# A change to a kernel

A Trainium2 kernel in raw Bass. Each change is traced through the code before it is run; then its result is given, and at the end why.

## The inputs

From the reference program:

~~~python
D_MODEL = 2048
BATCH = 1
SEQ = 1024
DEPTH = 2
CHUNK = 64
Q_BLOCK = 128
N_A_LAYERS = DEPTH // 2
N_B_LAYERS = DEPTH - N_A_LAYERS
MLA_HEADS = 16
MLA_NOPE = 128
MLA_ROPE = 64
MLA_V = 128
Q_RANK = 512
KV_RANK = 512
MLA_WIDTH = MLA_HEADS * MLA_V
MLA_IN = Q_RANK + KV_RANK + MLA_ROPE + MLA_WIDTH
ROPE_THETA = 10000.0
SW_HEADS = 32
SW_KV_HEADS = 4
SW_HEAD_DIM = 64
SW_WIDTH = SW_HEADS * SW_HEAD_DIM
WINDOW = 128
WIN_CHUNKS = WINDOW // CHUNK
ALIBI_MAX_EXP = 8.0
EPS = 1e-6
NEG = -1e30
kernel_name = "yoco_mla_swa_sink_hybrid"
_drawn_inputs = setup_inputs
def setup_inputs(seed: int = 0) -> dict:
    key = jax.random.key(seed)
    ks = jax.random.split(key, 24)
    f32 = jnp.float32
    def w(k, shape, fan_in):
        return jax.random.normal(k, shape, f32) * (fan_in ** -0.5)
    def gain(k, shape):
        return 1.0 + 0.02 * jax.random.normal(k, shape, f32)
    nA, nB = N_A_LAYERS, N_B_LAYERS
    return {
        "x": jax.random.normal(ks[0], (BATCH, SEQ, D_MODEL), f32),
        "a_norm_g": gain(ks[1], (nA, D_MODEL)),
        "a_w_in": w(ks[2], (nA, D_MODEL, MLA_IN), D_MODEL),
        "a_q_norm_g": gain(ks[3], (nA, Q_RANK)),
        "a_w_uq": w(ks[4], (nA, Q_RANK, MLA_HEADS * (MLA_NOPE + MLA_ROPE)), Q_RANK),
        "a_kv_norm_g": gain(ks[5], (nA, KV_RANK)),
        "a_w_ukv": w(ks[6], (nA, KV_RANK, MLA_HEADS * (MLA_NOPE + MLA_V)), KV_RANK),
        "a_qn_g": gain(ks[7], (nA, MLA_NOPE)),
        "a_qr_g": gain(ks[8], (nA, MLA_ROPE)),
        "a_kn_g": gain(ks[9], (nA, MLA_NOPE)),
        "a_kr_g": gain(ks[10], (nA, MLA_ROPE)),
        "a_w_o": w(ks[11], (nA, MLA_WIDTH, D_MODEL), MLA_WIDTH),
        "kv_norm_g": gain(ks[12], (D_MODEL,)),
        "w_kv": w(ks[13], (D_MODEL, 2 * SW_KV_HEADS * SW_HEAD_DIM), D_MODEL),
        "k_norm_g": gain(ks[14], (SW_HEAD_DIM,)),
        "b_norm_g": gain(ks[15], (nB, D_MODEL)),
        "b_w_in": w(ks[16], (nB, D_MODEL, 2 * SW_WIDTH), D_MODEL),
        "b_q_norm_g": gain(ks[17], (nB, SW_HEAD_DIM)),
        "b_sinks": 0.5 * jax.random.normal(ks[18], (nB, SW_HEADS), f32),
        "b_w_o": w(ks[19], (nB, SW_WIDTH, D_MODEL), SW_WIDTH),
    }
def setup_inputs(seed=0):
    import zlib
    import numpy as np
    out = dict(_drawn_inputs(seed))
    spreads = {}
    factors = {'a_norm_g': 8.0,
     'a_q_norm_g': 8.0,
     'a_kv_norm_g': 8.0,
     'a_qn_g': 8.0,
     'a_qr_g': 8.0,
     'a_kn_g': 8.0,
     'a_kr_g': 8.0,
     'kv_norm_g': 8.0,
     'k_norm_g': 8.0,
     'b_norm_g': 8.0,
     'b_q_norm_g': 8.0,
     'b_sinks': 5.718}
    for name, (base, spread) in spreads.items():
        noise = np.random.default_rng([zlib.crc32(name.encode()), seed]).standard_normal(out[name].shape)
        drawn = base * np.exp(spread * noise) if base else spread * noise
        out[name] = __import__('jax').numpy.asarray(drawn.astype(out[name].dtype))
    for name, factor in factors.items():
        out[name] = (out[name] * factor).astype(out[name].dtype)
    return out
~~~

## The kernel

This version passes the check below. Parts that the changes do not touch are left out, as marked.

~~~python
from contextlib import ExitStack
import concourse.bass as bass
from concourse import mybir
F32 = mybir.dt.float32
F32R = mybir.dt.float32r
ALU = mybir.AluOpType
ACT = mybir.ActivationFunctionType
AX = mybir.AxisListType
P = 128
D = 2048
TOK = 1024
NT = TOK // P
BANK = 512
# ... lines 14 to 16 left out
HEADS, NOPE, ROPE, VDIM = 16, 128, 64, 128
QW = NOPE + ROPE
KVW = NOPE + VDIM
GATE_COL = 2 * RANK + ROPE
SCALE_A = float(QW) ** -0.5
SWH, SWKV, SWD, CHUNK = 32, 4, 64, 64
# ... lines 23 to 28 left out
SUB = BANK // P
# ... lines 30 to 40 left out
        after = (runs[n + 1], 0, first + count) if n + 1 < len(runs) else None
# ... lines 42 to 49 left out
class Projection:
# ... lines 51 to 55 left out
    def build(self, nc):
        self.nc = nc
        kt, runs = self.KT, self.runs
        with ExitStack() as ctx:
# ... lines 60 to 67 left out
            banks = self.banks = ctx.enter_context(nc.psum_tensor(f"{self.name}_banks", [P, NT, BANK], F32))
# ... lines 69 to 77 left out
            bank_free = self.bank_free = sem("bank_free")
            out_stored = self.out_stored = sem("out_stored")
# ... lines 80 to 106 left out
            def _(act):
# ... lines 108 to 112 left out
                def split(run, i, j, k):
# ... lines 114 to 122 left out
                    nc.scalar.activation(w_hi[:, r, 0:w], w_raw[:, r, 0:w], ACT.Copy,
                                         scale=1.0 if gain is None else gain[:, k:k + 1])\
# ... lines 125 to 141 left out
            def _(dve):
# ... lines 143 to 148 left out
                def split(run, i, j, k):
                    w, r, gain = run["width"], k % RING, run["gain"]
                    raw, hi, lo = w_raw[:, r, 0:w], w_hi[:, r, 0:w].bitcast(F32), w_lo[:, r, 0:w]
                    dve.wait_ge(hi_made, j * kt + (k + 1))
                    if gain is None:
                        nc.vector.tensor_tensor(lo, raw, hi, ALU.subtract).then_inc(lo_made, 1)
# ... lines 155 to 173 left out
            def _(pool):
                pool.sem_inc(lo_made, RING)
                pool.sem_inc(used, RING)
                pool.sem_inc(bank_free, NT)
                pool.sem_inc(bank_full, NT)
                pool.sem_inc(out_stored, 16)
# ... lines 180 to 184 left out
            def _(pe):
                def slab(run, j):
                    w, base = run["width"], run.get("base", 0)
                    fills = 2 if run.get("swap") and w < P else NT
                    for k in range(kt):
# ... lines 190 to 193 left out
                        for t in range(fills):
                            if k == 0:
                                pe.wait_ge(bank_free, j * NT + (t + 1))
# ... lines 197 to 245 left out
    def sp_last(self, sp):
        sp.wait_ge(self.out_stored, 16 * (sum(run["count"] for run in self.runs) + 1))
class SquareSums:
    def __init__(self, projection, sb, sem, name, sums):
        self.p, self.name = projection, name
        self.total = [sb(f"{name}_total{n}", [P, TOK]) for n in range(sums)]
        self.squared = sem(f"{name}_squared")
        self.added = sem(f"{name}_added")
# ... lines 254 to 261 stand in the diff
    def clear(self, pool, ones):
        for n, total in enumerate(self.total):
            p = self.p.nc.gpsimd.memset(total[:, :], 0.0)
            p.then_inc(self.summed, 1)
# ... lines 266 to 268 left out
    def add(self, pool, j, n):
        for f in range(SUB):
            pool.wait_ge(self.squared, j * SUB + (f + 1))
            pool.wait_ge(self.added, j * SUB + (f + 2))
            self.p.nc.gpsimd.tensor_tensor(self.total[n][:, :], self.total[n][:, :],
                                           self.p.left_raw[:, f % 2, :], ALU.add).then_inc(self.added, 1)
    def over_partitions(self, pe, ones, slab_count, bank):
        pe.wait_ge(self.added, slab_count * SUB + 2)
# ... lines 277 to 283 left out
class PieceNorm:
# ... lines 285 to 292 left out
    def norm_squares(self, act, j, source, squares):
        act.wait_ge(self.bank_free, j * NT + 2 * NT)
# ... lines 295 to 316 left out
class Rotation:
# ... lines 318 to 328 left out
    def make_tables(self, pool, gain, scale):
        nc, half = self.nc, ROPE // 2
# ... lines 331 to 333 left out
        for tile, cols, by in ((self.cos, slice(0, ROPE), over(0, ROPE)), (self.sin, slice(0, half), over(half, ROPE)),
                               (self.sin, slice(half, ROPE), over(0, half))):
            nc.gpsimd.tensor_tensor(tile[:, :, cols], tile[:, :, cols], by, ALU.mult).then_inc(self.table_steps, 1)
        pool.wait_ge(self.table_steps, 3)
        for tile in (self.cos, self.sin):
            nc.gpsimd.tensor_scalar(tile[:, :, :], tile[:, :, :], scale, None, ALU.mult).then_inc(self.table_steps, 1)
        pool.wait_ge(self.table_steps, 5)
    def rotate(self, pool, m, source, target, heads):
        nc, half = self.nc, ROPE // 2
        lower, upper = slice(0, half), slice(half, ROPE)
        for h in range(heads):
            cos, sin, x, to, cross = self.cos, self.sin, source[:, :, h, :], target[:, :, h, :], self.cross[:, :, h, :]
            nc.gpsimd.tensor_tensor(to, x, cos[:, :, :], ALU.mult).then_inc(self.products, 1)
# ... lines 347 to 354 left out
class InProjectionA(Projection, PieceNorm, Rotation):
    name = "in_a"
    def __init__(self, io, keep):
# ... lines 358 to 361 left out
        self.runs = [
            dict(kind="c", width=BANK, count=1, weight=part(0, BANK), gain=gain, swap=True, waits_left=True),
# ... lines 364 to 424 left out
    def act_bank(self, act, run, i, j, t):
# ... lines 426 to 439 left out
        else:
            nc.scalar.activation(self.out[:, t, :], self.banks[:, t, :], ACT.Silu,
                                 scale=self.keep["x_factor"][:, t:t + 1]).then_inc(self.bank_free, 1)
# ... lines 443 to 448 left out
    def pe_end(self, pe, run, j):
        if run["kind"] == "k_r":
            pe.wait_ge(self.params_loaded, 16 * (len(self.keep["params"]) - 1))
            pe.wait_ge(self.bank_free, j * NT + NT + 2)
            for t in range(NT):
                last = self.nc.tensor.transpose(self.banks[:, 2, t * ROPE:(t + 1) * ROPE],
# ... lines 455 to 483 left out
    def sp_end(self, sp, run, i, j):
        io = self.io
        sp.wait_ge(self.bank_free, j * NT + 2 * NT)
        if run["kind"] == "c":
            dst, src = features_first(io["c_t"])[:, SUB * j:SUB * j + SUB, :], \
                self.out[:, :, :].rearrange("p (f n) c -> p f (n c)", n=2)
        elif run["kind"] == "k_r":
            sp.wait_ge(self.rotated, 2)
            for half in range(2):
                last = sp.dma_start(tokens_first(io["side_a"])[:, :, half * ROPE:(half + 1) * ROPE], self.key[:, :, 0, :])
                last.then_inc(self.key_stored if half else self.out_stored, 16)
            return
        else:
            dst, src = tokens_first(io["side_a"])[:, :, bass.ds(i * BANK + 2 * ROPE, BANK)], self.out[:, :, :]
# ... lines 498 to 524 left out
class HeadProjectionA(Projection, PieceNorm, Rotation):
# ... lines 526 to 529 left out
    def __init__(self, io, keep):
        self.io, self.keep = io, keep
        def run(kind, first, count, **more):
            w = io["a_w_uq"] if kind == "q" else io["a_w_ukv"]
            width = 2 * QW if kind == "q" else 2 * KVW
# ... lines 535 to 546 left out
        self.normed = sb("normed", [P, NT, BANK])
# ... lines 548 to 557 left out
    def heads_of(self, buffer, kind):
        width = 2 * QW if kind == "q" else 2 * KVW
        return buffer[:, :, 0:width].rearrange("p t (h c) -> p t h c", h=2)
    def sets(self, kind):
        source, squares, normed = (self.heads_of(x, kind) for x in (self.out, self.squares, self.normed))
        half = 2 * NT
# ... lines 564 to 568 left out
        for n in range(2):
            tiles = slice(n * NT // 2, (n + 1) * NT // 2)
# ... lines 571 to 574 left out
    def act_bank(self, act, run, i, j, t):
# ... lines 576 to 582 left out
        self.nc.scalar.activation(self.out[:, t, 0:w], self.banks[:, t, 0:w], ACT.Copy,
                                  scale=self.keep["c_factor"][:, column:column + 1]).then_inc(self.bank_free, 1)
    def act_end(self, act, run, i, j):
        kind = run["kind"]
        columns = slice(0, QW if kind == "q" else NOPE)
# ... lines 588 to 596 left out
    def scale(self, dve, kind, j):
# ... lines 598 to 610 left out
    def store(self, sp, kind, m, j):
        if kind == "q":
            sp.wait_ge(self.rotated, j * 2 + 3)
            dst = tokens_first(self.io["q_a"])[:, :, bass.ds(m * (2 * QW), 2 * QW)]
            for half in (1, 0):
                tiles = slice(half * NT // 2, (half + 1) * NT // 2)
                sp.dma_start(dst[:, tiles, :], self.normed[:, tiles, 0:2 * QW]).then_inc(self.out_stored, 16)
        else:
            sp.wait_ge(self.scaled, j * 2 + 3)
            dst = self.kv_columns(m)
# ... lines 621 to 639 left out
class OutProjection(Projection):
# ... lines 641 to 657 left out
    def rows(self, dram, j):
# ... lines 659 to 682 left out
    def sp_end(self, sp, run, i, j):
        for half in range(2):
            sp.wait_ge(self.bank_free, j * NT + (half + 1) * NT // 2 + NT)
            sp.dma_start(self.rows(self.result, j)[:, half * SUB // 2:(half + 1) * SUB // 2, :],
                         self.out[:, half * NT // 2:(half + 1) * NT // 2, :].rearrange("p (f n) c -> p f (n c)", n=2))\
              .then_inc(self.out_stored, 16)
    def sp_last(self, sp):
        sp.wait_ge(self.out_stored, 32 * (D // BANK) + 16)
    def pe_last(self, pe):
        if self.factor is not None:
            for half in range(2):
                pe.wait_ge(self.x_sums.added, D // BANK * SUB + 2)
# ... lines 695 to 697 left out
    def dve_last(self, dve):
# ... lines 699 to 701 left out
        rows = self.rows_factor
        for to, sums in ((self.root[:, :], self.banks[:, 0, 0:NT]),
                         (rows[:, :].rearrange("p (n c) -> p n c", n=2), self.banks[:, 1:3, :])):
            self.nc.vector.tensor_scalar(to, sums, 1.0 / D, EPS, ALU.mult, ALU.add).then_inc(self.mean_made, 1)
        dve.wait_ge(self.root_made, 2)
        self.nc.vector.reciprocal(self.factor[:, :], self.root[:, :]).then_inc(self.mean_made, 1)
        self.nc.vector.reciprocal(rows[:, :], rows[:, :]).then_inc(self.mean_made, 1)
# ... lines 709 to 713 left out
class InProjectionB(Projection, PieceNorm):
# ... lines 715 to 728 left out
        self.normed = sb("normed", [P, NT, BANK])
# ... lines 730 to 732 left out
    def dve_bank(self, dve, run, i, j, t):
        if run["kind"] == "gate":
            if t == 0:
                dve.wait_ge(self.out_stored, j * 32 + 16)
            dve.wait_ge(self.bank_full, j * NT + (t + 1 + NT))
            self.nc.vector.tensor_tensor(self.out[:, t, :], self.banks[:, t, :],
                                         self.keep["x2_rows"][:, t % 2 * BANK:(t % 2 + 1) * BANK], ALU.mult)\
                .then_inc(self.bank_free, 1)
    def act_bank(self, act, run, i, j, t):
        if run["kind"] == "gate":
            return
        if t == 0:
            act.wait_ge(self.out_stored, j * 32 + 16)
        act.wait_ge(self.bank_full, j * NT + (t + 1 + NT))
        self.nc.scalar.activation(self.out[:, t, :], self.banks[:, t, :], ACT.Copy,
                                  scale=self.keep["x2_factor"][:, t:t + 1]).then_inc(self.bank_free, 1)
    def act_end(self, act, run, i, j):
        if run["kind"] != "gate":
            self.norm_squares(act, j, self.out[:, :, :], self.normed[:, :, :])
        else:
            for half in range(2):
                act.wait_ge(self.bank_free, j * NT + (half + 1) * NT // 2 + NT)
# ... lines 755 to 765 left out
    def sets(self):
        sets = []
        heads = BANK // SWD
        for n in range(2):
            tiles = slice(n * NT // 2, (n + 1) * NT // 2)
            source, squares = (x[:, tiles, :].rearrange("p t (h c) -> p (t h) c", c=SWD) for x in (self.out, self.normed))
# ... lines 772 to 774 left out
    def sp_beside(self, sp, run, i, j, k):
        before = run.get("before")
        if not before or k != self.FINISH + 1:
            return
        half, dst = BANK // 2, tokens_first(self.io["proj_b"])
        if before == "kv":
            sp.wait_ge(self.bank_free, j * NT + NT)
            sp.dma_start(dst[:, :, half:BANK], self.out[:, :, half:BANK]).then_inc(self.v_stored, 16)
# ... lines 783 to 794 stand in the diff
        m = i + run.get("first", 0)
        rows = features_first(self.io["gate_b_t"])[:, bass.ds(m * SUB, SUB), :]
        for half in range(2):
            sp.wait_ge(self.gated, m * 2 + (half + 1))
            sp.dma_start(rows[:, half * SUB // 2:(half + 1) * SUB // 2, :],
                         self.out[:, half * NT // 2:(half + 1) * NT // 2, :].rearrange("p (f n) c -> p f (n c)", n=2))\
              .then_inc(self.out_stored, 16)
    def sp_last(self, sp):
        sp.wait_ge(self.out_stored, 32 * (sum(run["count"] for run in self.runs)) + 16)
class LatentAttention:
    PREPS = 6
    def __init__(self, io, keep):
        self.io, self.keep = io, keep
    def build(self, nc):
        io, keep = self.io, self.keep
        with ExitStack() as ctx:
            sb = lambda n, s, d=F32: ctx.enter_context(nc.sbuf_tensor(f"mla_{n}", s, d))
            ps = lambda n, s: ctx.enter_context(nc.psum_tensor(f"mla_{n}", s, F32))
            sem = lambda n: nc.alloc_semaphore(f"mla_{n}")
            ident = keep["ident"]
# ... lines 815 to 824 left out
            kr_hi, kr_lo = sb("kr_hi", [P, TOK], F32R), sb("kr_lo", [P, TOK], F32R)
# ... lines 826 to 836 left out
            turned = [ps(f"turned{n}", [P, BANK]) for n in range(2)]
            out = ps("out", [P, BANK])
            turn = ps("turn", [P, BANK])
# ... lines 840 to 844 left out
            turn_hi = sem("turn_hi")
            turn_free = sem("turn_free")
# ... lines 847 to 859 left out
            stored = sem("stored")
            block = ctx.enter_context(nc.Block())
            KEY_USES = 2
            def prep_use(h, u):
# ... lines 864 to 869 stand in the diff
                if isinstance(h, int) and h == HEADS - 1:
                    return prep_use(HEADS, 0) + 2 + half
                if isinstance(h, int) and h == HEADS - 2:
                    return prep_use(HEADS, 0) + half
                return h * NT + (KEY_USES + 2 * self.PREPS + half + self.PREPS)
# ... lines 875 to 884 left out
            def step(h, b, t, lag):
                if t >= lag:
                    return None if known(h, HEADS) else (h, b, t - lag)
                return None if known(h, 0) else (h - 1, 1 - b, NT + t - lag)
            known = lambda h, n: isinstance(h, int) and h == n
            wide = lambda t: t >= SUB
            @block.sync
            def _(sp):
                def load_raw(h, b):
                    q = tokens_first(io["q_a"])
                    sp.dma_start(q_raw[b][:, :, 0:QW], q[:, :, bass.ds(h * QW, QW)]).then_inc(raw_loaded[b], 16)
                    sp.dma_start(q_raw[b][:, :, QW:], q[:, :, bass.ds(h * QW + NOPE, ROPE)]).then_inc(raw_loaded[b], 16)
# ... lines 897 to 901 left out
                sp.dma_start(k_r_raw, tokens_first(io["side_a"])[:, :, 0:2 * ROPE]).then_inc(k_r_loaded, 16)
                load_raw(0, 0)
                load_gate(0, 0)
                sp.wait_ge(turn_free, KEY_USES + 1)
                load_raw(1, 1)
                def body(h, b):
                    if not known(h, HEADS - 1):
                        if not known(h, 0):
                            sp.wait_ge(gated, h * NT + 2)
                        load_gate(h + 1, 1 - b)
                    if not (isinstance(h, int) and h >= HEADS - 2):
                        sp.wait_ge(turn_free, prep_use(h, self.PREPS - 1) + 2)
                        sp.wait_ge(v_split, h + 1)
                        load_raw(h + 2, b)
                    if not known(h, 0):
                        sp.wait_ge(turn_free, output_use(h - 1, 1) + 2)
                        sp.dma_start(io["o_a_t"][bass.ds((h - 1) * VDIM, VDIM), :], og_t[:, :]).then_inc(stored, 16)
                head_loop(sp, body)
                h = HEADS - 1
                sp.wait_ge(turn_free, output_use(h, 1) + 2)
                sp.dma_start(io["o_a_t"][h * VDIM:(h + 1) * VDIM, :], og_t[:, :]).then_inc(stored, 16)
                sp.wait_ge(stored, 16 * HEADS + 16)
# ... lines 924 to 932 stand in the diff
                        pe.wait_ge(raw_loaded[b], (h - b) * 24 + 48)
                    tiles = range(u % 2 * SUB, u % 2 * SUB + SUB)
                    raw = kv_raw[b] if u >= 4 else q_raw[b]
                    first = NOPE if u in (2, 3) else 0
                    turn_four(prep_use(h, u), [raw[:, t, first:first + P] for t in tiles])
                def score(h, b, t):
                    if t == 0:
                        pe.wait_ge(turn_free, prep_use(h, self.PREPS - 1) + 2)
                    pe.wait_ge(exped, h * NT + (t + 1))
                    rows = slice(t * P, t * P + P)
                    for first in range(0, (t + 1) * P, BANK):
                        end = min(first + BANK, (t + 1) * P)
                        c = slice(first, end)
                        to = scores[t % 2][:, c]
                        nc.tensor.matmul(to, qn_hi[b][:, rows], kn_hi[b][:, c], start=True, stop=False)
                        nc.tensor.matmul(to, qn_hi[b][:, rows], kn_lo[b][:, c], start=False, stop=False)
                        nc.tensor.matmul(to, qn_lo[b][:, rows], kn_hi[b][:, c], start=False, stop=False)
                        nc.tensor.matmul(to, qr[b][:, rows], kr_hi[:, c], start=False, stop=False)
                        final = end == (t + 1) * P
                        last = nc.tensor.matmul(to, qr[b][:, rows], kr_lo[:, c], start=False, stop=not final)
                        if final:
                            last = nc.tensor.matmul(scores[t % 2][:, end - CHUNK:end], edge[:, 0, :],
                                                    edge[:, 1, 0:CHUNK], start=False, stop=True)
                    last.then_inc(scored, 1)
                def turn_probs(h, t):
                    pe.wait_ge(exped, h * NT + (t + 3))
                    for n in range(2 if wide(t) else 1):
                        pe.wait_ge(p_free[n], h * NT + (t + 1) if n == 0 else h * SUB + (t - SUB + 1))
                        for m in range(n * SUB, min(n * SUB + SUB, t + 1)):
                            last = nc.tensor.transpose(turned[n][:, (m - n * SUB) * P:(m - n * SUB + 1) * P],
                                                       probs[t % 4][:, m * P:(m + 1) * P], ident[:, :])
                        last.then_inc(p_full[n], 1)
                def weigh(h, b, t):
# ... lines 966 to 968 left out
                    for m in range(t + 1):
                        if m == 0:
                            pe.wait_ge(p_free[0], h * NT + (t + 2))
                        if m == SUB:
                            pe.wait_ge(p_free[1], h * SUB + (t - SUB + 2))
# ... lines 974 to 976 left out
                        last = nc.tensor.matmul(out[:, 0:VDIM], pt_lo[t % 2][:, m, :], v[b][:, m, 0, :],
                                                start=False, stop=m == t, skip_group_check=True)
                    last.then_inc(summed, 1)
                def turn_output(h, b, half):
                    pe.wait_ge(gated, h * NT + (half * SUB + SUB + 2))
# ... lines 982 to 988 left out
                def slot(h, b, t):
# ... lines 990 to 996 left out
                    if t < self.PREPS:
                        if not (known(h, HEADS - 1) or known(h, HEADS)):
                            prepare(h + 1, 1 - b, t)
                    elif not known(h, 0):
                        turn_output(h - 1, 1 - b, t - self.PREPS)
# ... lines 1002 to 1007 left out
                head_loop(pe, body, after)
                for half in range(2):
                    turn_output(HEADS - 1, 1, half)
            @block.scalar
# ... lines 1012 to 1018 stand in the diff
                    split_hi(prep_use(h, u), prep_hi(h, u), to[:, cols], scale)
                def exp(h, t):
                    act.wait_ge(maxed, h * NT + (t + 1))
# ... lines 1022 to 1024 left out
                def split_probs(h, t):
                    act.wait_ge(summed, h * NT + (t + 1))
                    for n in range(2 if wide(t) else 1):
                        tiles = slice(n * SUB, min(n * SUB + SUB, t + 1))
                        act.wait_ge(p_full[n], h * NT + (t + 1) if n == 0 else h * SUB + (t - SUB + 1))
                        w = (tiles.stop - tiles.start) * P
                        nc.scalar.activation(pt_hi[t % 2][:, tiles, :].rearrange("p a c -> p (a c)"),
                                             turned[n][:, 0:w], ACT.Copy).then_inc(p_hi[n], 1)
                def take_second(h, t):
                    act.wait_ge(summed, h * NT + (t + 3))
                    act.wait_ge(inverted, h * NT + (t + 1))
                    nc.scalar.activation(second[t % 2][:, :], out[:, VDIM:2 * VDIM], ACT.Copy,
                                         scale=inverse[:, t:t + 1]).then_inc(second_taken, 1)
                act.wait_ge(gain_made, 1)
                for half in range(KEY_USES):
                    split_hi(half, half, kr_hi[:, half * BANK:(half + 1) * BANK], 1.0)
                for u in range(self.PREPS):
                    prepare(0, 0, u)
                def slot(h, b, t):
# ... lines 1044 to 1046 left out
                    if not known(h, HEADS):
# ... lines 1048 to 1051 left out
                    if t < self.PREPS and not (known(h, HEADS - 1) or known(h, HEADS)):
# ... lines 1053 to 1055 left out
                        slot(h, b, t)
                def after(h, b):
                    for t in range(3):
                        slot(h, b, t)
# ... lines 1060 to 1066 stand in the diff
                    else:
                        nc.vector.scalar_tensor_tensor(out=to, in0=turn[rows, :], scalar=scale, in1=hi, op0=ALU.mult,
                                                       op1=ALU.subtract).then_inc(turn_free, 1)
                def prepare(h, b, u):
# ... lines 1071 to 1080 stand in the diff
                                            negate=True).then_inc(maxed, 1)
                def split_probs(h, t):
                    dve.wait_ge(exped, h * NT + (t + 3))
                    nc.vector.reciprocal(inverse[:, t:t + 1], row_sum[:, t:t + 1]).then_inc(inverted, 1)
                    for n in range(2 if wide(t) else 1):
                        tiles = slice(n * SUB, min(n * SUB + SUB, t + 1))
                        w = (tiles.stop - tiles.start) * P
                        dve.wait_ge(p_hi[n], h * NT + (t + 1) if n == 0 else h * SUB + (t - SUB + 1))
                        flat = lambda x: x[:, tiles, :].rearrange("p a c -> p (a c)")
                        nc.vector.tensor_tensor(flat(pt_lo[t % 2]), turned[n][:, 0:w], flat(pt_hi[t % 2]).bitcast(F32),
# ... lines 1091 to 1097 left out
                def take_turned(h, half):
                    if half == 0:
                        dve.wait_ge(stored, h * 16 + 16)
                    dve.wait_ge(turn_full, output_use(h, half) + 1)
                    nc.vector.tensor_copy(og_t[:, half * BANK:(half + 1) * BANK], turn[:, :]).then_inc(turn_free, 1)
                nc.vector.tensor_scalar(q_gain_scaled[:, :], q_gain[:, :], SCALE_A, None, ALU.mult).then_inc(gain_made, 1)
# ... lines 1104 to 1110 stand in the diff
                    if not known(h, HEADS):
                        find_max(h, t)
                    if step(h, b, t, 2):
                        at, _, tile = step(h, b, t, 2)
# ... lines 1115 to 1118 left out
                    if t < self.PREPS:
                        if not (known(h, HEADS - 1) or known(h, HEADS)):
                            prepare(h + 1, 1 - b, t)
                    elif not known(h, 0):
                        take_turned(h - 1, t - self.PREPS)
# ... lines 1124 to 1133 left out
            def _(pool):
# ... lines 1135 to 1141 left out
                def split_v(h, b):
# ... lines 1143 to 1145 left out
                    raw = kv_raw[b][:, :, NOPE:KVW]
                    nc.gpsimd.tensor_tensor(v[b][:, :, 0, :], raw, ones[:, :].unsqueeze(1).to_broadcast([P, NT, VDIM]), ALU.mult).then_inc(v_hi_made, 1)
# ... lines 1148 to 1167 left out
class WindowAttention:
    GROUPS = SWH // 4
    KEYS = P + CHUNK
    PREPS = 6
    def __init__(self, io, keep):
        self.io, self.keep = io, keep
    def build(self, nc):
        io, keep = self.io, self.keep
        with ExitStack() as ctx:
            sb = lambda n, s, d=F32: ctx.enter_context(nc.sbuf_tensor(f"swa_{n}", s, d))
            ps = lambda n, s: ctx.enter_context(nc.psum_tensor(f"swa_{n}", s, F32))
            sem = lambda n: nc.alloc_semaphore(f"swa_{n}")
            ident = keep["ident"]
# ... lines 1181 to 1183 left out
            W, PREPS = self.KEYS, self.PREPS
# ... lines 1185 to 1211 left out
            turned = ps("turned", [P, BANK])
            side_turned = ps("side_turned", [P, BANK])
            turn = ps("turn", [P, BANK])
# ... lines 1215 to 1222 left out
            turn_hi = sem("turn_hi")
            turn_free = sem("turn_free")
# ... lines 1225 to 1237 left out
            side_free = sem("side_free")
# ... lines 1239 to 1245 left out
            SIDES = NT - 1
            LAST = self.GROUPS - 1
            known = lambda h, n: isinstance(h, int) and h == n
            def step(h, b, t, lag):
# ... lines 1250 to 1255 stand in the diff
                        slot(h, b, t)
                body(0, 0)
                with eng.Fori(0, (self.GROUPS - 2) // 2) as i:
                    body(i * 2 + 1, 1)
# ... lines 1260 to 1264 left out
            def _(sp):
                def load_raw(h, kv):
                    sp.dma_start(q_raw[:, :, :], tokens_first(io["proj_b"])[:, :, bass.ds(h * (4 * SWD) + BANK, 4 * SWD)])\
                      .then_inc(raw_loaded, 16)
                    keys = io["proj_b"][:, bass.ds(kv * SWD, SWD)]
                    for half in two:
                        sp.dma_start(k_raw[:, :, half * SWD:(half + 1) * SWD], tokens_first(keys)).then_inc(raw_loaded, 16)
                def load_values(kv):
                    values = io["proj_b"][:, bass.ds(kv * SWD + SWKV * SWD, SWD)]
                    sp.dma_start(v_raw[:, :, :], tokens_first(values)).then_inc(v_loaded, 16)
                    before = values[CHUNK:TOK - CHUNK, :].rearrange("(t p) w -> p t w", p=P)[0:CHUNK, :, :]
                    for rows in (slice(0, CHUNK), slice(CHUNK, P)):
                        sp.dma_start(side_raw[rows, 1:NT, :], before).then_inc(v_loaded, 16)
                        sp.dma_start(side_raw[rows, 0, :], values[0:CHUNK, :]).then_inc(v_loaded, 16)
                def rows_of(dram, h):
                    return features_first(dram)[:, bass.ds(h * 2, 2), :]
                def load_step_data(h, b):
                    sp.dma_start(bias[b][:, :, :, :].rearrange("p a b c -> p (a b c)"),
                                 io["alibi"][:, bass.ds(h * (4 * W), 4 * W)]).then_inc(bias_loaded[b], 16)
# ... lines 1284 to 1288 left out
                sp.wait_ge(turn_free, PREPS + 1)
# ... lines 1290 to 1292 left out
                def body(h, b, kv_after):
# ... lines 1294 to 1296 left out
                    if not known(h, LAST):
                        load_step_data(h + 1, 1 - b)
                        if not known(h, LAST - 1):
                            sp.wait_ge(turn_free, h * PREPS + (2 * PREPS + 1))
# ... lines 1301 to 1311 left out
                sp.wait_ge(stored, 16 * self.GROUPS + 32)
            @block.tensor
            def _(pe):
                def prepare(h, u):
# ... lines 1316 to 1324 stand in the diff
                    if t == 0:
                        pe.wait_ge(turn_free, h * PREPS + (PREPS + 1))
                    pe.wait_ge(biased, h * NT + (t + 1))
                    first = CHUNK if t == 0 else 0
                    keys = slice(t * P - CHUNK + first, t * P + P)
                    for m in range(4):
                        to = scores[t % 2][:, m // 2, m % 2 * W + first:(m % 2 + 1) * W]
                        queries = q[b][:, m, t * P:t * P + P]
                        nc.tensor.matmul(to, queries, k_hi[b][:, keys], start=True, stop=False)
                        last = nc.tensor.matmul(to, queries, k_lo[b][:, keys], start=False, stop=True)
                    last.then_inc(scored, 1)
                def turn_probs(h, b, t):
                    pe.wait_ge(normalised, h * NT + (t + 3))
                    if t >= 1:
                        pe.wait_ge(side_free, h * SIDES + t)
                        for x in two:
                            last = nc.tensor.transpose(side_turned[:, x * P:(x + 1) * P], probs[t % 4][:, x, P:2 * P],
                                                       ident[:, :])
                        last.then_inc(side_full, 1)
                    pe.wait_ge(p_free, h * NT + (t + 1))
                    for y in two:
                        for x in two:
                            at = (2 * y + x) * P
                            last = nc.tensor.transpose(turned[:, at:at + P], own(probs[t % 4])[:, x, y, :], ident[:, :])
                    last.then_inc(p_full, 1)
                def weigh(h, b, t):
# ... lines 1351 to 1354 left out
                    if t >= 1:
                        pe.wait_ge(side_free, h * SIDES + (t + 1))
# ... lines 1357 to 1361 left out
                    if t >= 1:
                        v_hi, v_lo = (v_side[b][:, t, n, :] for n in two)
                        s_high, s_low = flat(side_hi[t % 2]), flat(side_lo[t % 2])
                        products += [(v_hi, s_high), (v_hi, s_low), (v_lo, s_high)]
                    for n, (values, weights) in enumerate(products):
                        last = nc.tensor.matmul(out[:, 0:2 * P], values, weights, start=n == 0, stop=n == len(products) - 1)
                    last.then_inc(summed, 1)
                for u in range(PREPS):
                    prepare(0, u)
                pe.wait_ge(columns_made, COLUMNS)
                def slot(h, b, t):
                    if not known(h, self.GROUPS):
                        score(h, b, t)
                    if step(h, b, t, 2):
# ... lines 1376 to 1378 left out
                    if t < PREPS and not (known(h, LAST) or known(h, self.GROUPS)):
                        prepare(h + 1, t)
                group_loop(pe, slot)
            @block.scalar
# ... lines 1383 to 1388 stand in the diff
                        return
                    for y in two:
                        part = slice(y * SWD, (y + 1) * SWD)
                        last = nc.scalar.activation(q[b][part, u // 2 * 2 + y, cols], turn[part, :], ACT.Copy,
                                                    scale=q_gain[part, :])
                    last.then_inc(turn_hi, 1)
                def split_probs(h, b, t):
                    act.wait_ge(summed, h * NT + (t + 1))
                    if t >= 1:
                        act.wait_ge(side_full, h * SIDES + t)
                        nc.scalar.activation(flat(side_hi[t % 2]), side_turned[:, 0:2 * P], ACT.Copy)\
                            .then_inc(side_hi_made, 1)
                    act.wait_ge(p_full, h * NT + (t + 1))
                    nc.scalar.activation(flat(pt_hi[t % 2]), turned[:, :], ACT.Copy).then_inc(p_hi, 1)
# ... lines 1403 to 1411 left out
                for u in range(PREPS):
                    prepare(0, 0, u)
                def slot(h, b, t):
                    if step(h, b, t, 2):
                        split_probs(*step(h, b, t, 2))
                    if t < PREPS and not (known(h, LAST) or known(h, self.GROUPS)):
                        prepare(h + 1, 1 - b, t)
                    if not known(h, self.GROUPS):
                        exp(h, b, t)
                group_loop(act, slot)
            @block.vector
# ... lines 1423 to 1428 stand in the diff
                                                       in1=k_hi[b][:, cols].bitcast(F32), op0=ALU.mult, op1=ALU.subtract)\
                            .then_inc(turn_free, 1)
                        return
                    for y in two:
                        part, other = slice(y * SWD, (y + 1) * SWD), slice((1 - y) * SWD, (2 - y) * SWD)
                        m = u // 2 * 2 + y
                        last = nc.vector.scalar_tensor_tensor(out=q[b][other, m, cols], in0=turn[part, :],
                                                              scalar=q_gain[part, :], in1=q[b][part, m, cols].bitcast(F32),
                                                              op0=ALU.mult, op1=ALU.subtract)
                    last.then_inc(turn_free, 1)
                def find_max(h, b, t):
                    if t == 0:
                        if not known(h, 0):
                            dve.wait_ge(lowered, h * NT)
                            dve.wait_ge(sink_loaded, 16)
                        nc.vector.tensor_copy(neg_sink_now[:, :],
                                              neg_sink[:, bass.ds(h, 1), :].rearrange("p a b -> p (a b)"))\
# ... lines 1446 to 1449 left out
                    to, by_head = logits[t % 2], scores[t % 2][:, :, 0:2 * W].rearrange("p x (y c) -> p x y c", y=2)
# ... lines 1451 to 1465 left out
                def split_probs(h, b, t):
                    if t >= 1:
                        dve.wait_ge(side_hi_made, h * SIDES + t)
                        nc.vector.tensor_tensor(flat(side_lo[t % 2]), side_turned[:, 0:2 * P],
                                                flat(side_hi[t % 2]).bitcast(F32), ALU.subtract).then_inc(side_free, 1)
# ... lines 1471 to 1502 left out
            def _(pool):
# ... lines 1504 to 1511 left out
                def split_v(h, b, n):
# ... lines 1513 to 1516 left out
                    raw, to, rows, cols = (
# ... lines 1518 to 1520 left out
                    if n < 3:
                        once = ones[rows, :].unsqueeze(1).to_broadcast([rows.stop - rows.start, NT, SWD])
                        nc.gpsimd.tensor_tensor(to[rows, :, 0, cols], raw, once, ALU.mult).then_inc(v_hi_made, 1)
# ... lines 1524 to 1558 left out
def encoder(nc, io):
# ... lines 1560 to 1562 left out
    with ExitStack() as ctx:
        keep = {}
        for name, width in (("ident", P), ("a_norm_gain", KD), ("q_rank_gain", KR), ("kv_rank_gain", KR), ("qn_gain", 1),
                            ("kn_gain", 1), ("qr_gain", ROPE), ("kr_gain", ROPE), ("kv_norm_gain", KD),
                            ("b_norm_gain", KD), ("q_head_gain", 1), ("k_head_gain", 1)):
            keep[name] = ctx.enter_context(nc.sbuf_tensor(name, [P, width], F32))
        keep["params"] = list(keep.items())
        for name, width in (("x_factor", NT), ("c_factor", 2 * NT), ("x2_factor", NT), ("x2_rows", TOK)):
            keep[name] = ctx.enter_context(nc.sbuf_tensor(name, [P, width], F32))
# ... lines 1572 to 1583 left out
def kernel(**inputs):
# ... lines 1585 to 1588 left out
    columns = lambda g: np.ascontiguousarray(g.reshape(-1, P).T)
# ... lines 1590 to 1595 left out
    row, col = np.arange(P)[:, None], np.arange(P + CHUNK)[None, :]
# ... lines 1597 to 1601 left out
    arrays = dict(
# ... lines 1603 to 1609 left out
        ident=np.eye(P, dtype=np.float32), cos=np.concatenate([cos, cos], axis=1),
# ... lines 1611 to 1620 left out
~~~

## The check

Each version is built for the chip and then run in the instruction-level simulator with its race detector on. The run must end, and the outputs must be finite and agree with the reference within bounds. A version can fail by a data race, a semaphore race, a deadlock, NaN or inf, wrong values, a read of memory that it has not written, or a refusal by the build. The simulator fills memory that was never written with NaN and refuses most reads of bytes that still belong to an earlier tile.

## Change 1, to the kernel above

~~~diff
--- before.py
+++ after.py
@@ -254,8 +254,8 @@
         self.summed = sem(f"{name}_summed")
     def square(self, act, j):
         p = self.p
-        act.wait_ge(p.bank_free, j * NT + 2 * NT)
         for f in range(SUB):
+            act.wait_ge(p.bank_free, j * NT + (2 * f + 2 + NT))
             act.wait_ge(self.added, j * SUB + (f + 1))
             p.nc.scalar.activation(p.left_raw[:, f % 2, :].rearrange("p (n c) -> p n c", n=2),
                                    p.out[:, 2 * f:2 * f + 2, :], ACT.Square).then_inc(self.squared, 1)
@@ -783,12 +783,13 @@
             sp.wait_ge(self.v_stored, 16)
         sp.wait_ge(self.scaled, j * 2)
         if before == "kv":
-            sp.dma_start(dst[:, :, 0:half], self.normed[:, :, 0:half]).then_inc(self.out_stored, 32)
+            columns, width = 0, half
         else:
             q = i if run["kind"] == "q" else D // BANK - 1
-            for tiles in (slice(0, NT // 2), slice(NT // 2, NT)):
-                sp.dma_start(dst[:, tiles, bass.ds(q * BANK + BANK, BANK)], self.normed[:, tiles, :])\
-                  .then_inc(self.out_stored, 16)
+            columns, width = q * BANK + BANK, BANK
+        for tiles in (slice(0, NT // 2), slice(NT // 2, NT)):
+            sp.dma_start(dst[:, tiles, bass.ds(columns, width)], self.normed[:, tiles, 0:width])\
+              .then_inc(self.out_stored, 16)
     def sp_end(self, sp, run, i, j):
         if run["kind"] != "gate":
             return
@@ -864,6 +865,8 @@
                 if isinstance(h, int) and h < 2:
                     return KEY_USES + h * self.PREPS + u
                 return h * NT + (KEY_USES + 2 * self.PREPS - 2 * NT + u)
+            in_start = lambda use: isinstance(use, int) and use < KEY_USES + self.PREPS
+            bank_of = lambda use: turned[0] if in_start(use) and use % 2 == 1 else turn
             def prep_hi(h, u):
                 return h * self.PREPS + (KEY_USES + u)
             def output_use(h, half):
@@ -924,9 +927,12 @@
             @block.tensor
             def _(pe):
                 def turn_four(use, tiles):
-                    pe.wait_ge(turn_free, use + 1)
+                    if not in_start(use):
+                        pe.wait_ge(turn_free, use + 1)
+                    elif use > 1:
+                        pe.wait_ge(turn_free, use)
                     for m, tile in enumerate(tiles):
-                        last = nc.tensor.transpose(turn[:, m * P:(m + 1) * P], tile, ident[:, :])
+                        last = nc.tensor.transpose(bank_of(use)[:, m * P:(m + 1) * P], tile, ident[:, :])
                     last.then_inc(turn_full, 1)
                 def prepare(h, b, u):
                     if u == 0:
@@ -1012,7 +1018,7 @@
             def _(act):
                 def split_hi(use, hi_use, to, scale):
                     act.wait_ge(turn_full, use + 1)
-                    nc.scalar.activation(to, turn[:, :], ACT.Copy, scale=scale).then_inc(turn_hi, 1)
+                    nc.scalar.activation(to, bank_of(use)[:, :], ACT.Copy, scale=scale).then_inc(turn_hi, 1)
                 def prepare(h, b, u):
                     cols = slice(u % 2 * BANK, u % 2 * BANK + BANK)
                     to, scale = ((qn_hi[b], q_gain_scaled[:, :]), (qr[b], 1.0), (kn_hi[b], k_gain[:, :]))[u // 2]
@@ -1060,7 +1066,8 @@
                 head_loop(act, body, after)
             @block.vector
             def _(dve):
-                def split_lo(hi_use, to, hi, scale, rows=slice(0, P)):
+                def split_lo(use, hi_use, to, hi, scale, rows=slice(0, P)):
+                    turn = bank_of(use)
                     dve.wait_ge(turn_hi, hi_use + 1)
                     if scale is None:
                         nc.vector.tensor_tensor(to, turn[rows, :], hi, ALU.subtract).then_inc(turn_free, 1)
@@ -1071,10 +1078,10 @@
                     cols = slice(u % 2 * BANK, u % 2 * BANK + BANK)
                     if u in (2, 3):
                         low = qr[b][ROPE:P, cols]
-                        split_lo(prep_hi(h, u), low, low.bitcast(F32), None, rows=slice(ROPE, P))
+                        split_lo(prep_use(h, u), prep_hi(h, u), low, low.bitcast(F32), None, rows=slice(ROPE, P))
                     else:
                         hi, lo, scale = (qn_hi[b], qn_lo[b], q_gain_scaled) if u < 2 else (kn_hi[b], kn_lo[b], k_gain)
-                        split_lo(prep_hi(h, u), lo[:, cols], hi[:, cols].bitcast(F32), scale[:, :])
+                        split_lo(prep_use(h, u), prep_hi(h, u), lo[:, cols], hi[:, cols].bitcast(F32), scale[:, :])
                 def find_max(h, t):
                     dve.wait_ge(scored, h * NT + (t + 1))
                     nc.vector.tensor_reduce(neg_max[:, t:t + 1], scores[t % 2][:, 0:(t + 1) * P], AX.X, ALU.max,
@@ -1104,7 +1111,7 @@
                 dve.wait_ge(gain_made, 1)
                 for half in range(KEY_USES):
                     cols = slice(half * BANK, (half + 1) * BANK)
-                    split_lo(half, kr_lo[:, cols], kr_hi[:, cols].bitcast(F32), None)
+                    split_lo(half, half, kr_lo[:, cols], kr_hi[:, cols].bitcast(F32), None)
                 for u in range(self.PREPS):
                     prepare(0, 0, u)
                 def slot(h, b, t):
@@ -1250,6 +1257,8 @@
                 if t >= lag:
                     return None if known(h, self.GROUPS) else (h, b, t - lag)
                 return None if known(h, 0) else (h - 1, 1 - b, NT + t - lag)
+            turns = (turn, turned)
+            bank_of = lambda h, u: turns[u % 2] if known(h, 0) else turns[0]
             def group_loop(eng, slot):
                 def body(h, b):
                     for t in range(NT):
@@ -1316,9 +1325,12 @@
                     if u == 0:
                         pe.wait_ge(raw_loaded, h * 48 + 48)
                     raw, col = (k_raw, 0) if u >= 4 else (q_raw, u // 2 * P)
-                    pe.wait_ge(turn_free, h * PREPS + (u + 1))
+                    if not known(h, 0):
+                        pe.wait_ge(turn_free, h * PREPS + (u + 1))
+                    elif u > 1:
+                        pe.wait_ge(turn_free, u)
                     for m in range(SUB):
-                        last = nc.tensor.transpose(turn[:, m * P:(m + 1) * P], raw[:, u % 2 * SUB + m, col:col + P],
+                        last = nc.tensor.transpose(bank_of(h, u)[:, m * P:(m + 1) * P], raw[:, u % 2 * SUB + m, col:col + P],
                                                    ident[:, :])
                     last.then_inc(turn_full, 1)
                 def score(h, b, t):
@@ -1383,6 +1395,7 @@
             def _(act):
                 def prepare(h, b, u):
                     cols = slice(u % 2 * BANK, u % 2 * BANK + BANK)
+                    turn = bank_of(h, u)
                     act.wait_ge(turn_full, h * PREPS + (u + 1))
                     if u >= 4:
                         nc.scalar.activation(k_hi[b][:, cols], turn[:, :], ACT.Copy, scale=k_gain[:, :]).then_inc(turn_hi, 1)
@@ -1423,6 +1436,7 @@
             def _(dve):
                 def prepare(h, b, u):
                     cols = slice(u % 2 * BANK, u % 2 * BANK + BANK)
+                    turn = bank_of(h, u)
                     dve.wait_ge(turn_hi, h * PREPS + (u + 1))
                     if u >= 4:
                         nc.vector.scalar_tensor_tensor(out=k_lo[b][:, cols], in0=turn[:, :], scalar=k_gain[:, :],
~~~

### Trace

**Step 1. The hunks, in order.**
- `SquareSums.square`: one wait for `j*NT + 2*NT` becomes a wait per `f` for `j*NT + (2*f+2+NT)`. It touches `out`, `left_raw` and `bank_free`.
- `InProjectionB.sp_beside`: the kv store, one DMA with +32, becomes two half-tile DMAs with +16 each on `out_stored`.
- MLA helpers: `in_start` and `bank_of` send odd uses below 8 to PSUM `turned[0]`.
- MLA PE `turn_four`: uses 0 and 1 lose their `turn_free` wait; uses 2 to 7 wait for `use`.
- MLA ACT `split_hi` and DVE `split_lo` read `bank_of(use)`. `split_lo` gains a `use` argument at three call sites.
- Window: `turns` and `bank_of(h, u)`; group 0 alternates `turn` and `turned`. PE has no wait at u = 0, 1 and waits for `u` at 2 to 5. ACT and DVE `prepare` bind a local `turn`.

**Step 2. Square sums.** With j=0 the waits are 10, 12, 14, 16 and f reads `out[:, 2f:2f+2, :]`. With the credit of 8, value 10 means two evacuations. Do these finish in tile order? `OutProjection.sp_end` already reads tiles 0 to 3 after `j*NT + 4 + NT`, so its counts follow the tiles. The evacuation lines of run "c" in `InProjectionA` are left out. For the middle slab j=1, f=2, the wait is 22 = 8+8+6, tiles 0 to 5.

The destination `left_raw[:, f % 2, :]` is still guarded by `added >= j*SUB + f+1`. Could raw left data still be in use there at j=0? A bank is evacuated only after its last k, and banks 0 and 1 of a features-first slab cover both token halves, so the last left tile has been split by then. The split lines themselves are left out. Nothing printed breaks here.

**Step 3. The kv store.** Columns are 0 and width 256; the tile halves are 0:4 and 4:8. The source is `normed[:, tiles, 0:256]` and the destination has the same shape. The wait `scaled >= j*2` precedes both. The sum is 32, as before, and printed waits are on `j*32 + 16`, full sums. An intermediate DMA count is never awaited, which suits the Trainium skill's page on DMA, where only the full increment shows that data has landed. Closed.

**Step 4. MLA banks and names.** Uses 0 and 1 are key halves; `prep_use(0, u)` gives 2 to 7; `prep_use(1, 0)` = 8. The banks run turn, turned0, turn, turned0, and so on to use 7 in turned0. Use 8 is in `turn`. A register h makes `isinstance` false and selects `turn`. PE, ACT and DVE compute the same `use`. The local `turn` in `split_lo` does not affect the `turn` that the `bank_of` closure takes from `build`.

Use 2 writes `turn` again after `turn_free >= 2`. With the credit of 1 that is one DVE release, use 0. DVE reads only after `turn_hi`, so the ACT read has ended too. Use 7 waits for 7: six releases, uses 0 to 5, and use 5 was the last in turned0. Concurrent PE, ACT and DVE accesses therefore sit in different banks or are ordered, as the PSUM page of the Trainium skill requires per bank and quadrant.

**Step 5. When does `turned[0]` go back to probabilities?** `turn_probs(0, 0)` is later on PE than `score(0, 0, 0)`, which waits `turn_free >= prep_use(0, 5)+2` = 9, i.e. eight releases plus the credit. Use 7 is free by then. Closed by that wait. Use 8 waits for 9 as well.

**Step 6. Window banks.** u = 0..5 alternates `turn`, `turned`. u=2 waits for 2, u=5 for 5: releases of u = 0..3, the last `turned` user being 3. `score` at t=0 waits for 7, six releases and the credit, before `turn_probs` writes `turned`. Group 1 has `turns[0]` and waits from 7. The data order holds.

**Step 7. What did the removed first wait order?** In the old code use 0 waited for `turn_free >= 1`. No DVE release can come before use 0, so only the initial credit met that wait. The credit's own line is left out, but the sums need it: `KEY_USES + 1` and `PREPS + 1` mean all listed releases plus one. DVE and ACT preambles as printed issue no credit; `Projection` gives its credits from Pool with `pool.sem_inc`. The likely source is the omitted Pool lines.

Now run PE at use 2, `wait_ge(turn_free, 2)`. Uses 0 and 1 need no release, so DVE can release both. The available increments are credit, DVE release 0 and DVE release 1. Value 2 comes from {credit, release 0} or from {release 0, release 1}. The printed lines have nothing making DVE, ACT or PE follow the credit: ACT and DVE wait on `gain_made`, `turn_full` and `turn_hi`. By the printed lines, this is a wait that different increments can meet.

**Step 8. Does the late credit damage data?** No. A missing credit makes any count stand for more DVE releases, and these are in order. SP's `turn_free >= 3` means at least releases 0 and 1 either way. At 9 the credit is indispensable, since only eight start releases exist. Thus no overwrite and no deadlock; the fault is in the semaphore alone. The window repeats it at u=2 with value 2.

**Step 9. Does the passing code contain such a wait?** `bank_full` has a Pool credit of 8 not ordered with PE's increments. But the first evacuation waits for 9, and PE can supply only 8 until banks are freed, so the credit is always needed. `bank_free`, `stored` (16) and `exped` are likewise met first by their credits. The start of `turn_free` now differs from these.

**Step 10. Weighing.** The banks, counts and operands all trace clean, and every transpose goes to a whole PSUM bank. Two doubts remain: the credit may be ordered by an omitted line, and the detector might accept a harmless ambiguity. The forecast is a semaphore race on `mla_turn_free`, met at PE's wait for 2 before use 2, which stands on any schedule as long as the credit is unordered. Should it pass, the riskiest new access is use 7 in `turned[0]`, closed by `score`'s wait for 9.

Verdict before the run: it fails with a semaphore race (chance of passing: 42 in 100).

### Result

The version failed with a semaphore race.

~~~text
SemaphoreRace: PE (I-13519) waits for semaphore $111 swa_turn_free >= 2, which can be met by Pool (I-16042) (incremented it to 1), DVE (I-15297) (incremented it to 2) and also by DVE (I-15297) (incremented it to 2), DVE (I-15300) (incremented it to 3): on hardware the wait may pass after either.
~~~

## Trying a fix

Step 7 found this fault, in its window form: PE's wait for 2 on `swa_turn_free` is the one at `u` = 2. Pool's increment to 1 is the credit; DVE I-15297 and I-15300 are releases 0 and 1. `mla_turn_free` needs the same cure at use 2.

~~~diff
--- before.py
+++ after.py
@@ -930,6 +930,6 @@
                     if not in_start(use):
                         pe.wait_ge(turn_free, use + 1)
-                    elif use > 1:
-                        pe.wait_ge(turn_free, use)
+                    elif use != 1:
+                        pe.wait_ge(turn_free, max(use, 1))
                     for m, tile in enumerate(tiles):
                         last = nc.tensor.transpose(bank_of(use)[:, m * P:(m + 1) * P], tile, ident[:, :])
@@ -1328,6 +1328,6 @@
                     if not known(h, 0):
                         pe.wait_ge(turn_free, h * PREPS + (u + 1))
-                    elif u > 1:
-                        pe.wait_ge(turn_free, u)
+                    elif u != 1:
+                        pe.wait_ge(turn_free, max(u, 1))
                     for m in range(SUB):
                         last = nc.tensor.transpose(bank_of(h, u)[:, m * P:(m + 1) * P], raw[:, u % 2 * SUB + m, col:col + P],
~~~

Use 0 again waits for 1, which only the credit can meet, since every DVE release follows that use. At the wait for 2, release 1 then follows both counted increments, the credit and release 0. The two banks still alternate and no total changes. Deadlock is unlikely, because the passing version had the same first wait. The remaining risk is a hidden fault, such as the earlier reads in `square`, whose evacuation lines are partly left out. Chance of passing: 85 in 100.

The patched version passed the check.

The run confirms that the patched version has no race left that the check reports; it was not run on a chip. In the window the patch cures the fault by ordering the credit before every release. It gives up only the unwaited start of use 0; use 1 still overlaps. "`mla_turn_free` needs the same cure at use 2" does not hold: the message names only the window's semaphore, and PE's left-out wait for `edge_made` before use 0 already orders the MLA credit.

## Why change 1 failed

The rule, that one wait must not be open to different increments, comes from the message; an increment left uncounted is safe when it is ordered after the wait, and also when it is ordered after the counted ones. Before the change, the first wait put the credit before every release: no DVE release could come before use 0, so only the credit met it. After the change, release 1 is ordered neither after the wait for 2 nor after the credit.

A chip would not be harmed, by the code: a late credit makes the count 2 stand for two releases instead of one, and u=2 reuses `turn`, freed by the first.

The trace in hindsight. The mechanism was right, but its lead place was not the one reported. Step 7 decided it, and the last line of step 8 carries it to the window.

Step 10's "a semaphore race on `mla_turn_free`" did not come: the message names `swa_turn_free`. An omitted line already orders the MLA credit: PE waits for `edge_made` before use 0, and Pool raises `edge_made` only after it has issued the credit.

The result confirms the Pool source of the credit for the window, which steps 7 to 9 had to take from left-out lines, and settles both doubts of step 10 there. The sums of steps 5, 6 and 8 hold.

To carry over. When a change removes the first wait on a semaphore that starts with a credit from another engine, check whether the next wait can be met by releases alone; examine each semaphore so changed separately, since other waits may order one credit and not another.
